# A change to a kernel

A Trainium2 kernel in Tile. Each change is traced through the code before it is run; then its result is given, and at the end why.

## The inputs

From the reference program:

~~~python
D_MODEL = 1024
BATCH = 1
SEQ = 1024
DEPTH = 1
DEC_BATCH = 8
DEC_SEQ = 1
PAST_LEN = 8192
PAGE_SIZE = 128
D_CONV = D_MODEL
CONV_A_WIDTH = 31
D_SSM = D_MODEL
SSM_HEAD_DIM = 64
SSM_HEADS = D_SSM // SSM_HEAD_DIM
SSM_GROUPS = 2
D_STATE = 128
SSM_CONV_WIDTH = 4
SSM_CHUNK = 128
D_XBC = D_SSM + 2 * SSM_GROUPS * D_STATE
D_MIX = D_CONV + D_SSM
D_IN = 2 * D_CONV + D_SSM + D_XBC + SSM_HEADS
D_FF = 2816
FFN_RES_WEIGHT = 0.5
NORM_EPS = 1e-5
kernel_name = "hybrid_conformerconv_ssd_macaron_step"
_first_inputs = setup_inputs
_narrow_inputs = setup_inputs
~~~

The reference program's inputs, by name, type and shape:

~~~text
x_prompt: float32 [1, 1024, 1024]
x_sample: float32 [8, 1, 1024]
state_conv_a: float32 [1, 8, 30, 1024]
state_conv_b: float32 [1, 8, 3, 1536]
state_ssm: float32 [1, 8, 16, 64, 128]
ffn1_norm: float32 [1, 1024]
ffn1_w_gate: float32 [1, 1024, 2816]
ffn1_w_up: float32 [1, 1024, 2816]
ffn1_w_down: float32 [1, 2816, 1024]
mix_norm: float32 [1, 1024]
w_in: float32 [1, 1024, 4624]
conv_dw_w: float32 [1, 31, 1024]
conv_dw_b: float32 [1, 1024]
conv_ln_g: float32 [1, 1024]
conv_ln_b: float32 [1, 1024]
ssm_conv_w: float32 [1, 4, 1536]
ssm_conv_b: float32 [1, 1536]
ssm_dt_bias: float32 [1, 16]
ssm_a_log: float32 [1, 16]
ssm_d: float32 [1, 16]
ssm_norm: float32 [1, 1024]
w_out: float32 [1, 2048, 1024]
ffn2_norm: float32 [1, 1024]
ffn2_w_gate: float32 [1, 1024, 2816]
ffn2_w_up: float32 [1, 1024, 2816]
ffn2_w_down: float32 [1, 2816, 1024]
final_norm: float32 [1024]
~~~

## The kernel

This version passes the check below. Parts that the changes do not touch are left out, as marked.

~~~python
import numpy as np
import concourse.bass as bass
import concourse.tile as tile
from concourse import mybir
F32 = mybir.dt.float32
F32R = mybir.dt.float32r
I32 = mybir.dt.int32
AF = mybir.ActivationFunctionType
ALU = mybir.AluOpType
P = 128
D_ = 1024
KT = 8
FF = 2816
NFT = FF // P
# ... lines 15 to 17 left out
WA = 31
WB = 4
EPS = 1e-5
NPR = 512
# ... lines 22 to 28 stand in the diff
_o = 0
for _n, _w in (
    ("ffn1_norm", 8), ("mix_norm", 8), ("ffn2_norm", 8), ("final_norm", 8),
    ("dw_w", 8 * WA), ("dw_b", 8), ("ln_g", 8), ("ln_b", 8),
    ("sc_w", 12 * WB), ("sc_b", 12), ("ssm_norm", 8), ("dskip", 8),
    ("dt_bias", 16), ("a_log", 16),
):
    _V[_n] = (_o, _w)
    _o += _w
# ... lines 38 to 43 stand in the diff
    n = 1
    for d in x.shape[1:]:
        n *= d
    return n
# ... lines 48 to 53 stand in the diff
        t, e = self.ready[name]
        return t + (eng.own if e is eng else LATENCY)
# ... lines 56 to 69 stand in the diff
    def note(self, eng, reads, write, cost):
        self.settle(reads, write)
        s = max(eng.t, self.used.get(write, 0.0), self.at(write, eng))
        for r in reads:
            s = max(s, self.at(r, eng))
        e = s + cost
        eng.t = eng.free(s, e)
        self.ready[write] = (e, eng)
        for r in reads:
            self.used[r] = max(self.used.get(r, 0.0), e)
    def can(self, eng, names, now, tol, but=None):
        if eng.t > now + eng.ahead:
            return False
        lim = max(eng.t, now) + tol if eng.ahead else now - MARGIN
        for q in self.late:
            if q is but:
                break
            if q[2] in names:
                return False
        return all(self.at(n, eng) <= lim for n in names)
    def pump(self, now):
        again = True
        while again:
            again = False
# ... lines 94 to 100 stand in the diff
    def __init__(self, clk, eng, cost, own, ahead):
        self.clk, self.eng, self.cost, self.own, self.ahead, self.t = clk, eng, cost, own, ahead, 0.0
    def free(self, s, e):
        return e
    def __getattr__(self, op):
        f = getattr(self.eng, op)
        def call(*a, **k):
            aps = [x for x in (*a, *k.values()) if hasattr(x, "shape")]
            out = k["out"] if "out" in k else a[0]
            self.clk.note(self, [named(x) for x in aps if x is not out], named(out), self.cost(op, aps, k))
            return f(*a, **k)
        return call
class Queue(Eng):
    line = 0.0
    def free(self, s, e):
        return s + 0.5
def cost_v(op, aps, k):
    return 0.07 + (0.0062 if op == "reciprocal" else 0.00104) * max(size(x) for x in aps) + 0.06 * any(hasattr(k.get(q), "shape") for q in ("scalar", "scalar1"))
class CostS:
    def __init__(self):
        self.table = None
    def __call__(self, op, aps, k):
        c = 0.095 + 0.00083 * size(k["out"]) + 0.0935 * sum(hasattr(k.get(q), "shape") for q in ("scale", "bias"))
# ... lines 124 to 138 left out
def body(tc, xt0, xt1, vec, tri, eye, hexp, wgu1, wgu2,
# ... lines 140 to 142 left out
    PS = bass.MemoryType.PSUM
    cons = tc.alloc_tile_pool(name="cons", bufs=1)
    wp = tc.alloc_tile_pool(name="wp", bufs=3)
# ... lines 146 to 148 left out
    pm = tc.alloc_tile_pool(name="pm", bufs=4, space=PS)
    px = tc.alloc_tile_pool(name="px", bufs=4, space=PS)
    dr = tc.alloc_tile_pool(name="dr", bufs=1, space=bass.MemoryType.DRAM)
    clk = Clock()
    V = Eng(clk, nc.vector, cost_v, 0.12, AHEAD_V)
    S = Eng(clk, nc.scalar, CostS(), 0.05, AHEAD_S)
    T = Eng(clk, nc.tensor, cost_t, 0.0, 0.0)
    D = Queue(clk, nc.sync, cost_d, 0.0, 0.0)
    A = Queue(clk, nc.scalar, cost_d, 0.0, 0.0)
    G = nc.gpsimd
    uid = [0]
    def store(out, in_):
        clk.defer(D, [in_], out, lambda: D.dma_start(out=out, in_=in_))
    def need(eng, *tiles, banks=0):
        return eng, [named(t) for t in tiles], banks
    def slot(n=SLOT, dt=F32, nm="s"):
        uid[0] += 1
        t = sp.tile([P, SLOT], dt, tag="slot", name=f"{nm}{uid[0]}")
        return t[:, :n]
    def tiny(n, nm="t", dt=F32, bufs=None):
        uid[0] += 1
        return tp.tile([P, n], dt, tag=f"tiny{nm}", name=f"{nm}{uid[0]}", bufs=bufs)
    banks = [[0.0, None] for _ in range(4)]
    def aux():
        uid[0] += 1
        t = px.tile([P, 512], F32, tag="aux", name=f"aux{uid[0]}")
        min((q for q in banks if q[1] is None), key=lambda q: q[0])[1] = t
        return t
    def drop(t):
        q = next(q for q in banks if q[1] is t)
        q[0], q[1] = clk.used.get(named(t), 0.0), None
# ... lines 180 to 197 stand in the diff
    def fmm(out, lhsT, rhs):
        T.matmul(out, lhsT, rhs, start=True, stop=True)
    def tr(out, in_, idn):
        T.transpose(out, in_, idn)
    vc = cons.tile([P, NV], F32, name="vc")
    D.dma_start(out=vc[:, :32], in_=vec[:, :32])
    def vv(nm, i=0, w=1):
        o = _V[nm][0] + i
        return vc[:, o:o + w]
# ... lines 207 to 215 left out
    def constants():
        D.dma_start(out=triu, in_=tri)
        D.dma_start(out=wdt_raw, in_=wdt)
        D.dma_start(out=sext[:, :WB - 1], in_=scb)
        yield need(S, wdt_raw)
        w3 = wdt_raw.rearrange("p (k m) -> p k m", k=KT)
        S.activation(out=wdt_hl[:, :, 0], in_=w3, func=AF.Copy)
        yield need(V, wdt_hl)
        V.tensor_tensor(out=wdt_hl[:, :, 1], in0=w3, in1=wdt_hl[:, :, 0].bitcast(F32), op=ALU.subtract)
        yield need(S, vc)
        S.activation(out=aneg, in_=vv("a_log", 0, 16), func=AF.Exp)
        yield need(V, aneg)
        V.tensor_scalar(out=aneg, in0=aneg, scalar1=-1.0, scalar2=None, op0=ALU.mult)
    uctx = cons.tile([P, KT, WA - 1], F32, name="uctx")
    xctx = cons.tile([P, 12, WB - 1], F32, name="xctx")
    hst = [cons.tile([P, 512], F32, name=f"hst{g}") for g in range(2)]
    xsp = [dr.tile([KT, P, NTOK[h]], F32, name=f"xsp{h}") for h in range(2)]
# ... lines 233 to 257 stand in the diff
        for k in range(nk):
            ah, al = acts[k]
            wh = hi[:, k * m:k * m + m]
            wl = lo[:, k * m:k * m + m]
            for j, (ww, aa) in enumerate(((wh, ah), (wh, al), (wl, ah))):
                for q, (c, n) in zip(ps, blocks or BLOCKS[h]):
                    T.matmul(q[:m, :n], ww, aa[:, c:c + n], start=k == 0 and j == 0, stop=k == nk - 1 and j == 2)
            if k % CHUNK == CHUNK - 1:
                run.step()
    def rsqrt_small(v, n):
# ... lines 268 to 270 left out
        V.tensor_scalar(out=t, in0=v.bitcast(I32), scalar1=1, scalar2=None, op0=ALU.logical_shift_right)
        V.tensor_scalar(out=y.bitcast(I32), in0=t, scalar1=-1, scalar2=0x5F3759DF, op0=ALU.mult, op1=ALU.add)
        for _ in range(3):
            V.scalar_tensor_tensor(out=a, in0=y, scalar=-0.5, in1=y, op0=ALU.mult, op1=ALU.mult)
            V.tensor_tensor(out=a, in0=a, in1=v, op=ALU.mult)
            V.scalar_tensor_tensor(out=y, in0=a, scalar=1.5, in1=y, op0=ALU.add, op1=ALU.mult)
        return y
    def rstd_stat(acc, n, dim):
        nch = -(-n // P)
        ps = aux()
# ... lines 281 to 284 left out
        V.tensor_scalar(out=v, in0=ps[:, :nch], scalar1=1.0 / dim, scalar2=EPS, op0=ALU.mult, op1=ALU.add)
        drop(ps)
        return rsqrt_small(v, nch)
    def spread(y, n):
        pb = [aux()]
# ... lines 290 to 295 left out
    def gather(pb, n, out, scale=1.0):
# ... lines 297 to 300 left out
    def rstd_task(acc, n, dim, out):
        yield need(T, acc, banks=1)
        y = rstd_stat(acc, n, dim)
        yield need(T, y, banks=1 + (n > NPR))
        pb = spread(y, n)
        yield need(S, *pb)
        gather(pb, n, out)
    def add_sq(acc, t, first):
# ... lines 309 to 312 left out
        S.activation(out=q, in_=t, func=AF.Square)
        clk.defer(V, [q], acc, lambda: V.tensor_tensor(out=acc, in0=acc, in1=q, op=ALU.add))
    def rms_task(st, h, gname, spill=None):
        n = NTOK[h]
        rs = slot(n, nm="rs")
        yield from rstd_task(st.acc, n, D_, rs)
        hn = []
        last = None
        for k in range(KT + 1):
            if k < KT:
                yield need(V, st.x[k], rs)
                t = slot(n, nm="hn")
                V.scalar_tensor_tensor(out=t, in0=st.x[k][:, :n], scalar=vv(gname, k), in1=rs, op0=ALU.mult, op1=ALU.mult)
                if spill:
                    store(spill[k], st.x[k][:, :n])
                st.x[k] = None
            if last is not None:
                yield need(S, last)
# ... lines 331 to 336 stand in the diff
        while len(st.x) < min(d + 2, KT):
            t = slot(NTOK[h], nm="x")
            D.dma_start(out=t, in_=src[len(st.x)])
# ... lines 340 to 350 stand in the diff
        def gate(f):
# ... lines 352 to 358 stand in the diff
            if late_norm:
                for q, o, r in each(ps, h, t, st.rs):
                    V.tensor_tensor(out=o, in0=q, in1=r, op=ALU.mult)
                S.activation(out=t, in_=t, func=AF.Silu)
            else:
                for q, o in each(ps, h, t):
                    S.activation(out=o, in_=q, func=AF.Silu)
            return ps
        def up(f):
            def go(w):
                cur["u"] = mmt(h)
                mm3(cur["u"], w, st.hn, h, KT)
            def post():
                t = cur.pop(("t", f))
                for q, o in each(cur.pop("u"), h, t):
                    V.tensor_tensor(out=o, in0=o, in1=q, op=ALU.mult)
                if late_norm:
                    V.tensor_tensor(out=t, in0=t, in1=st.rs, op=ALU.mult)
                hs[f] = split(t, h)
# ... lines 378 to 394 stand in the diff
                    add_sq(st.acc, st.x[d], d == 0)
# ... lines 396 to 402 stand in the diff
            c, m = ((0, TAIL), (TAIL, n - TAIL))[b]
            def go(w):
                if b == 0:
                    kept[d] = w
                cur["d"] = [mmt(1)[0]]
                mm3(cur["d"], kept[d], [hs[f0 + i] for i in range(nf)], h, nf, blocks=((c, m),))
            def post():
                o = st.x[d][:, c:c + m]
                V.scalar_tensor_tensor(out=o, in0=cur["d"][0][:, :m], scalar=0.5, in1=o, op0=ALU.mult, op1=ALU.add)
                if d == 0:
                    st.acc = slot(m, nm="acc")
# ... lines 414 to 422 stand in the diff
                out += [gate(done), up(done)]
                done += 1
            if last and gi == len(groups) - 1:
                out += [end(d, b) for b in range(2) for d in range(KT)]
            else:
                out += [down(gi, d) for d in range(KT)]
        return out
    def win_units(h, st, mx):
        def ready():
            return st.hn is not None
        n = NTOK[h]
        cur = {}
        def mmul(m, post):
# ... lines 436 to 442 stand in the diff
                for q, o in each(cur.pop(KT + i), h, sg):
                    S.activation(out=o, in_=q, func=AF.Sigmoid)
            def post_a():
                sg = cur["sg"]
# ... lines 447 to 449 left out
                else:
                    S.activation(out=u[:, :WA - 1], in_=uctx[:, i, :], func=AF.Copy)
                for q, o, r in each(cur.pop(i), h, u[:, WA - 1:], sg):
                    V.tensor_tensor(out=o, in0=r, in1=q, op=ALU.mult)
                if h == 0:
                    S.activation(out=uctx[:, i, :], in_=u[:, NPR:NPR + WA - 1], func=AF.Copy)
                else:
                    store(ca_p[i], u[:, NPR:NPR + WA - 1])
                mx.u.append(u)
            return [mmul(KT + i, post_b), mmul(i, post_a)]
        def dtu():
            def go(w):
                ps = cur["dt"] = mmt(h)
                for k, (ah, al) in enumerate(st.hn):
                    both = wdt_hl[:, k].rearrange("p j m -> p (j m)")
                    for j, (ww, aa) in enumerate(((both, ah), (both[:, :HEADS], al))):
                        for q, (c, w) in zip(ps, BLOCKS[h]):
                            T.matmul(q[:ww.shape[-1], :w], ww, aa[:, c:c + w], start=k == 0 and j == 0,
                                     stop=k == KT - 1 and j == 1)
                    run.step()
            def post():
# ... lines 471 to 477 stand in the diff
                r = slot(SLOT, nm="xr")
                if h == 0:
                    G.memset(r[:, :WB - 1], 0.0)
                else:
                    S.activation(out=r[:, :WB - 1], in_=xctx[:, i, :], func=AF.Copy)
                for q, o in each(ps, h, r[:, WB - 1:]):
                    S.activation(out=o, in_=q, func=AF.Copy)
                if h == 0:
                    S.activation(out=xctx[:, i, :], in_=r[:, NPR:NPR + WB - 1], func=AF.Copy)
                    S.activation(out=sext[:, WB - 1, i, :], in_=r[:, NPR + WB - 1:NPR + WB - 1 + NS], func=AF.Copy)
                else:
                    store(cb_p[i], r[:, NPR:NPR + WB - 1])
                run.add([taps(i, r)], True)
            return mmul(24 + i, post)
        def taps(i, r):
            yield need(S, r)
            y = slot(n, nm="xc")
            S.activation(out=y[:, :NPR], in_=r[:, :NPR], func=AF.Identity, scale=vv("sc_w", i * WB), bias=vv("sc_b", i))
            if h == 0:
                pr = tiny(NS * WB, "cs").rearrange("p (k b) -> p k b", b=NS)
                yield need(V, sext)
                V.tensor_tensor(out=pr, in0=sext[:, :, i], op=ALU.mult,
                                in1=vv("sc_w", i * WB, WB)[:, :, None].to_broadcast([P, WB, NS]))
# ... lines 501 to 504 left out
            for k in range(1, WB):
                yield need(V, y)
                V.scalar_tensor_tensor(out=y[:, :NPR], in0=r[:, k:k + NPR], scalar=vv("sc_w", i * WB + k),
                                       in1=y[:, :NPR], op0=ALU.mult, op1=ALU.add)
            del r
            yield need(S, y)
            S.activation(out=y, in_=y, func=AF.Silu)
# ... lines 512 to 515 left out
        def zu(i):
            def post():
                z = slot(n, nm="z")
                for q, o in each(cur.pop(16 + i), h, z):
                    S.activation(out=o, in_=q, func=AF.Silu)
                store(zsp[h][i], z)
                mx.z += 1
                if i == KT - 1:
                    st.hn = None
            return mmul(16 + i, post)
        out = []
        for i in range(KT):
            out += glu(i)
        out.append(dtu())
# ... lines 530 to 538 stand in the diff
                if j == 0:
                    reload(st, h, xsp[h], d)
                cur["p"] = mmt(h)
                mm3(cur["p"], w, mx.ysh if j else mx.yah, h, KT)
            def post():
                for q, o in each(cur["p"], h, st.x[d]):
                    V.tensor_tensor(out=o, in0=q, in1=o, op=ALU.add)
                if j:
# ... lines 547 to 562 stand in the diff
        nch = NCH + (h == 0)
        w = nch * HEADS
        yield need(T, mx.dtT, banks=1)
        ps = aux()
# ... lines 567 to 576 left out
        V.tensor_tensor(out=c3(x), in0=p4[:, :, 0], op=ALU.add,
                        in1=vv("dt_bias", 0, 16)[:, None, :].to_broadcast([P, nch, HEADS]))
        yield need(V, x)
        V.tensor_tensor(out=c3(x), in0=c3(x), in1=p4[:, :, 1], op=ALU.add)
        drop(ps)
        yield need(V, x)
        e = tl("de")
        V.scalar_tensor_tensor(out=e, in0=x, scalar=-1.0, in1=x, op0=ALU.mult, op1=ALU.max)
        yield need(S, e)
        S.activation(out=e, in_=e, func=AF.Exp, scale=-1.0)
        yield need(V, e)
        q = tl("dq")
        V.tensor_scalar(out=q, in0=e, scalar1=2.0, scalar2=None, op0=ALU.add)
# ... lines 590 to 592 left out
        V.tensor_tensor(out=e, in0=e, in1=q, op=ALU.mult)
        yield need(V, e)
        V.tensor_tensor(out=q, in0=e, in1=e, op=ALU.mult)
        yield need(V, q)
        p = tl("dp")
        V.tensor_scalar(out=p, in0=q, scalar1=1.0 / 17, scalar2=None, op0=ALU.mult)
# ... lines 599 to 601 left out
        V.tensor_scalar(out=x, in0=x, scalar1=0.0, scalar2=None, op0=ALU.max)
        V.scalar_tensor_tensor(out=p, in0=p, scalar=1.0, in1=e, op0=ALU.add, op1=ALU.mult)
        yield need(V, p)
        mx.dt = tl("dt")
        V.scalar_tensor_tensor(out=mx.dt, in0=p, scalar=2.0, in1=x, op0=ALU.mult, op1=ALU.add)
        yield need(V, mx.dt)
        mx.a = tl("da")
        V.tensor_tensor(out=c3(mx.a), in0=c3(mx.dt), op=ALU.mult,
                        in1=aneg[:, None, :].to_broadcast([P, nch, HEADS]))
        mx.dtT = None
        W = NCH * HEADS
        yield need(T, mx.a, banks=1)
# ... lines 614 to 618 left out
        S.activation(out=acsT[:W], in_=ps[:W, :P], func=AF.Copy)
        store(acsd[h].rearrange("c h t -> (c h) t"), acsT[:W])
        mx.cd = tiny(W, "cd", bufs=1)
        S.activation(out=mx.cd, in_=ps[:, P:P + W], func=AF.Copy)
        drop(ps)
        yield need(T, acsT, banks=1)
# ... lines 625 to 627 left out
        mx.acs = tiny(W, "acs", bufs=1)
        S.activation(out=mx.acs, in_=ps[:, :W], func=AF.Copy)
        drop(ps)
        yield need(V, mx.acs)
        mx.dte = tiny(W, "dte", bufs=1)
        V.tensor_tensor(out=mx.dte, in0=mx.cd, in1=mx.acs, op=ALU.subtract)
        yield need(S, mx.dte)
        S.activation(out=mx.dte, in_=mx.dte, func=AF.Exp)
        S.activation(out=mx.cd, in_=mx.cd, func=AF.Exp)
    def ssd_steps(h, mx):
        def loads(k):
# ... lines 639 to 645 left out
            if h or c:
                ee = rp.tile([P, 4, P], F32, tag="ee", name=f"ee{h}{k}")
                for j in range(2):
                    src = acsd[h][c, g * 8:g * 8 + 8].rearrange("(t j) i -> j t i", j=2)[j]
                    D.dma_start(out=ee[j * HD:(j + 1) * HD], in_=src[None].to_broadcast([HD, 4, P]))
            return ab, ee
        def chunk(k, ab, ee):
# ... lines 653 to 709 left out
            src = yp
# ... lines 711 to 721 left out
            else:
                yield need(V, yo, ee)
                src = slot(512, nm="t1")
# ... lines 725 to 746 left out
    def sample_steps(mx):
        n = NTOK[0]
        o = NCH * HEADS
        yield need(T, mx.dt, mx.a, banks=1)
        ps = aux()
        for j, src in enumerate((mx.dt, mx.a)):
# ... lines 753 to 764 left out
        pb = aux()
# ... lines 766 to 769 left out
        S.activation(out=bc[:NS], in_=pb[:NS], func=AF.Copy)
# ... lines 771 to 780 left out
        S.activation(out=da.rearrange("p (t b) -> p t b", t=KT), in_=ps3[:, :, 1], func=AF.Exp)
# ... lines 782 to 789 left out
        todo = [(g, bh, t) for g in range(2) for bh in range(2) for t in range(g * 4, g * 4 + 4)]
# ... lines 791 to 833 left out
        mx.ya = []
# ... lines 835 to 887 left out
        mx.sum = acc
    def ln_steps(h, mx):
# ... lines 890 to 892 left out
        mx.sum = None
        yield need(T, acc, banks=1 + (h == 0))
        mu = slot(n, nm="mu")
        pb = [aux()]
# ... lines 897 to 912 left out
        rs = slot(n, nm="rs")
# ... lines 914 to 921 left out
    def gate_steps(h, mx):
# ... lines 923 to 941 left out
        for g in range(2):
            rs = slot(n, nm="rs")
# ... lines 944 to 948 left out
    def mix_tasks(h, mx, other):
# ... lines 950 to 960 left out
        def gate():
            yield lambda: mx.ssd_done and (h == 1 or mx.sample_done)
            del mx.xs[KT:]
            yield from gate_steps(h, mx)
            mx.gate_done = True
            yield lambda: other.ffns > h and mx.ya_ready
            mx.ysh = []
            for i in range(KT):
                yield need(S, mx.xs[i])
                mx.ysh.append(split(mx.xs[i], h))
                mx.xs[i] = None
            mx.ys_ready = True
# ... lines 973 to 983 left out
    def final_task(st, acc, yt, c, n, direct=False):
        yield need(T, acc, banks=1)
        y = rstd_stat(acc, n, D_)
        yield need(T, y, banks=1 + (n > NPR))
        pb = spread(y, n)
        rs = pb[0][:, :min(n, NPR)]
        if not direct:
            rs = slot(n, nm="rs")
# ... lines 992 to 1001 left out
    class Runner:
        def __init__(self):
            self.tasks = []
            self.first = []
        def add(self, gens, urgent=False):
            (self.first if urgent else self.tasks).extend([None, g] for g in gens)
        def one(self, tol):
            for tasks in (self.first, self.tasks):
                for tk in tasks:
                    q = tk[0]
                    if callable(q) and not q():
                        continue
                    if isinstance(q, tuple) and not (clk.can(q[0], q[1], T.t, tol) and spare(q[2], T.t)):
                        continue
# ... lines 1016 to 1021 left out
        def step(self):
            clk.pump(T.t)
            while self.one(0.0) or self.one(TOL):
                clk.pump(T.t)
        def until(self, ready):
            tries = 0
            while not ready():
                self.step()
# ... lines 1030 to 1070 stand in the diff
        m.dt_done = m.ssd_done = m.sample_done = m.gate_done = m.ya_ready = m.ys_ready = False
    run = Runner()
    def act(fn):
        return ("act", fn)
# ... lines 1075 to 1086 stand in the diff
        sb.x = []
        for k in range(KT):
            t = slot(NTOK[1], nm="x")
            D.dma_start(out=t, in_=xt1[k])
            sb.x.append(t)
    def first_norm_b():
        load_b()
        def go():
            sb.acc = slot(NTOK[1], nm="acc")
            for k in range(KT):
                yield need(S, sb.x[k])
                add_sq(sb.acc, sb.x[k], k == 0)
            yield from rms_task(sb, 1, "ffn1_norm")
        run.add([go()])
    prog = f1a[:6] + [act(first_norm_b)] + f1a[6:] + [start_norm(sa, 0, "mix_norm")] + f1b[:LEAD]
    prog += [act(lambda: run.add(mix_tasks(0, mx[0], sb)))] + win_units(0, sa, mx[0])
# ... lines 1103 to 1112 stand in the diff
        sa.rs = slot(n, nm="rs")
        sa.late = True
        raw = wp.tile([P, 1024], F32, tag="raw", name="wr0", bufs=RAWS)
# ... lines 1116 to 1130 stand in the diff
            sa.hn.append(split_scaled(sa.x[k], 0, vv("ffn1_norm", k)))
            if k < 2:
                c = slice(k * 512, (k + 1) * 512)
                S.activation(out=hi[:, c], in_=raw[:, c], func=AF.Copy)
                V.tensor_tensor(out=lo[:, c], in0=raw[:, c], in1=hi[:, c].bitcast(F32), op=ALU.subtract)
            if k > 1:
                clk.settle([named(sa.acc)], None)
                add_sq(sa.acc, sa.x[k - 2], k == 2)
        ws = {0: (hi, lo), 1: parts(1, raws.pop(1))}
        for k in (KT - 2, KT - 1):
            add_sq(sa.acc, sa.x[k], False)
        clk.settle([named(ws[1][1])], None)
        clk.settle([named(sa.acc)], None)
        def first_norm():
            yield from rstd_task(sa.acc, n, D_, sa.rs)
# ... lines 1146 to 1184 stand in the diff
SAMPLE_LATE = True
CHUNK = 1
AHEAD_V = 1.3
AHEAD_S = 1.3
# ... lines 1189 to 1191 left out
def prep(inputs):
# ... lines 1193 to 1196 left out
    def tT(a):
        return np.ascontiguousarray(a.T.reshape(-1, P, a.shape[0]))
# ... lines 1199 to 1201 left out
    def cols(v):
        return v.reshape(-1, P).T
    parts = [cols(g[n]) for n in ("ffn1_norm", "mix_norm", "ffn2_norm", "final_norm")]
    parts.append(g["conv_dw_w"].T.reshape(KT, P, WA).transpose(1, 0, 2).reshape(P, -1))
    parts += [cols(g[n]) for n in ("conv_dw_b", "conv_ln_g", "conv_ln_b")]
    parts.append(g["ssm_conv_w"].T.reshape(12, P, WB).transpose(1, 0, 2).reshape(P, -1))
    parts += [cols(g["ssm_conv_b"]), cols(g["ssm_norm"]), cols(np.repeat(g["ssm_d"], HD))]
# ... lines 1209 to 1216 left out
    for i in (1, 2):
        gt = ktile(g[f"ffn{i}_w_gate"])
        up = ktile(g[f"ffn{i}_w_up"])
        d[f"wgu{i}"] = np.ascontiguousarray(np.stack([gt, up], 2))
        d[f"wd{i}"] = ktile(g[f"ffn{i}_w_down"])
    d["win"] = ktile(g["w_in"][:, :36 * P])
    wdt = g["w_in"][:, 36 * P:]
    d["wdt"] = np.ascontiguousarray(wdt.reshape(KT, P, HEADS).transpose(1, 0, 2).reshape(P, -1))
    d["wout"] = ktile(g["w_out"]).reshape(KT, P, 2, 1024)
# ... lines 1226 to 1229 left out
OUTS = {
    "yt0": (KT, P, NTOK[0]), "yt1": (KT, P, NTOK[1]),
# ... lines 1232 to 1234 left out
def post(r):
    y0 = r["yt0"].reshape(D_, -1).T
    y1 = r["yt1"].reshape(D_, -1).T
    c = np.ascontiguousarray
    return (
        c(np.concatenate([y0[:NPR], y1], 0)[None]),
        c(y0[NPR:][:, None, :]),
        c(r["ca_p"].reshape(D_, WA - 1).T[None, None]),
        c(r["cb_p"].reshape(-1, WB - 1).T[None, None]),
        c(r["st_p"].T.reshape(HEADS, HD, P)[None, None]),
        c(r["ca_s"].reshape(D_, WA - 1, NS).transpose(2, 1, 0)[None]),
        c(r["cb_s"].transpose(3, 1, 2, 0).reshape(NS, WB - 1, -1)[None]),
        c(r["st_s"].transpose(2, 1, 0, 3).reshape(NS, HEADS, HD, P)[None]),
    )
# ... lines 1249 to 1255 stand in the diff
        args[k] = nc.dram_tensor(k, a.shape, mybir.dt.from_np(a.dtype), kind="ExternalInput").ap()
    for k, s in OUTS.items():
        args[k] = nc.dram_tensor(k, s, F32, kind="ExternalOutput").ap()
    with tile.TileContext(nc) as tc:
        body(tc, **args)
    r = _run(nc, [arrays], core_ids=[0])
    return post({k: np.array(r.results[0][k]) for k in OUTS})
~~~

## The check

Each version is built for the chip and then run in the instruction-level simulator with its race detector on. The run must end, and the outputs must be finite and agree with the reference within bounds. A version can fail by a data race, a semaphore race, a deadlock, NaN or inf, wrong values, a read of memory that it has not written, or a refusal by the build. The simulator fills memory that was never written with NaN and refuses most reads of bytes that still belong to an earlier tile. Tile gives a tile its slot at its first write; tiles of one tag take their slots in the order in which the code first writes them, while other ready work may be reordered; a deadlock over slots is found when the kernel is built.

## Change 1, to the kernel above

~~~diff
--- before.py
+++ after.py
@@ -22,7 +22,7 @@
 NTOK = (NPR + NS, NPR)
 BLOCKS = (((0, 260), (260, 260)), ((0, 512),))
 GROUPS = (6, 5, 5, 6)
-GROUPS_LAST = (6, 6, 6, 4)
+GROUPS7 = (3, 4, 4, 4, 3, 4)
 SLOT = 552
 NCH = 4
 _V = {}
@@ -38,6 +38,12 @@
 NV = _o
 class State:
     pass
+class Unit:
+    def __init__(self, src, cols, go, post, ready, own=False, fill=None, free=1):
+        self.src, self.cols, self.go, self.post, self.ready = src, cols, go, post, ready
+        self.own, self.fill = own, fill
+        self.free = free if fill else int(src is not None)
+        self.rings = 1 if fill else 2 * (src is not None and not own)
 def named(x):
     return (getattr(x, "tensor", None) or x).name
 def size(x):
@@ -48,6 +54,7 @@
 class Clock:
     def __init__(self):
         self.ready, self.used, self.late = {}, {}, []
+        self.count, self.turn = 0, None
     def at(self, name, eng):
         if name not in self.ready:
             return 0.0
@@ -56,14 +63,18 @@
     def reuse(self, new, old):
         self.used[named(new)] = max(self.used.get(named(old), 0.0), self.ready.get(named(old), (0.0,))[0])
     def defer(self, eng, reads, write, fn):
-        self.late.append((eng, [named(r) for r in reads], named(write), fn))
+        self.late.append((eng, [named(r) for r in reads], named(write), fn, self.count))
+        self.count += 1
+    def emit(self, q):
+        was, self.turn = self.turn, q[4]
+        q[3]()
+        self.turn = was
     def settle(self, reads, write):
         i = 0
         while i < len(self.late):
-            eng, r, w, fn = self.late[i]
-            if w in reads or w == write or write in r:
-                self.late.pop(i)
-                fn()
+            _, r, w, _, at = self.late[i]
+            if (w in reads or w == write or write in r) and (self.turn is None or at < self.turn):
+                self.emit(self.late.pop(i))
                 i = 0
             else:
                 i += 1
@@ -94,7 +105,7 @@
             for q in self.late:
                 if self.can(q[0], q[1] + [q[2]], now, 0.0, q):
                     self.late.remove(q)
-                    q[3]()
+                    self.emit(q)
                     again = True
                     break
 class Eng:
@@ -180,18 +191,15 @@
     def spare(n, now):
         return sum(q[1] is None and q[0] <= now for q in banks) >= n
     mms = []
+    def bank():
+        uid[0] += 1
+        t = pm.tile([P, 512], F32, tag="mm", name=f"mm{uid[0]}")
+        if len(mms) >= 4:
+            clk.reuse(t, mms.pop(0))
+        mms.append(t)
+        return t
     def mmt(h, side=False):
-        uid[0] += 1
-        if side:
-            return [aux() for _ in BLOCKS[h]]
-        out = []
-        for b in range(len(BLOCKS[h])):
-            t = pm.tile([P, 512], F32, tag="mm", name=f"mm{uid[0]}_{b}")
-            if len(mms) >= 4:
-                clk.reuse(t, mms.pop(0))
-            mms.append(t)
-            out.append(t)
-        return out
+        return [aux() if side else bank() for _ in BLOCKS[h]]
     def each(ps, h, *tiles):
         for q, (c, n) in zip(ps, BLOCKS[h]):
             yield (q[:, :n], *(t[:, c:c + n] for t in tiles))
@@ -233,25 +241,19 @@
     zsp = [dr.tile([KT, P, NTOK[h]], F32, name=f"zsp{h}") for h in range(2)]
     acsd = [dr.tile([NCH, HEADS, P], F32, name=f"acsd{h}") for h in range(2)]
     bcd = dr.tile([4, NS, P], F32, name="bcd")
-    def split(t, h):
-        n = NTOK[h]
+    def split(t, h, n=None):
+        n = n or NTOK[h]
         hi = slot(n, F32R, "hi")
         lo = slot(n, F32R, "lo")
         S.activation(out=hi, in_=t[:, :n], func=AF.Copy)
         clk.defer(V, [t, hi], lo, lambda: V.tensor_tensor(out=lo, in0=t[:, :n], in1=hi.bitcast(F32), op=ALU.subtract))
         return hi, lo
-    def split_scaled(t, h, scale, late=False):
+    def split_scaled(t, h, scale):
         n = NTOK[h]
         hi = slot(n, F32R, "hi")
         lo = slot(n, F32R, "lo")
         S.activation(out=hi, in_=t[:, :n], func=AF.Copy, scale=scale)
-        def rest():
-            V.scalar_tensor_tensor(out=lo, in0=t[:, :n], scalar=scale, in1=hi.bitcast(F32), op0=ALU.mult,
-                                   op1=ALU.subtract)
-        if late:
-            clk.defer(V, [t, hi], lo, rest)
-        else:
-            rest()
+        V.scalar_tensor_tensor(out=lo, in0=t[:, :n], scalar=scale, in1=hi.bitcast(F32), op0=ALU.mult, op1=ALU.subtract)
         return hi, lo
     def mm3(ps, w, acts, h, nk, m=P, blocks=None):
         hi, lo = w
@@ -331,6 +333,35 @@
                 hn.append(split(last, h))
             last = t
         st.hn = hn
+    def norm7(st, h, gname, rs, whole):
+        n = NTOK[h]
+        m = n // 2
+        st.hn7, tt = [None] * KT, []
+        for k in range(KT // 2):
+            ts = []
+            for j in (k, k + KT // 2):
+                yield need(V, st.x[j], rs)
+                t = slot(n, nm="hn")
+                V.scalar_tensor_tensor(out=t, in0=st.x[j][:, :n], scalar=vv(gname, j), in1=rs, op0=ALU.mult, op1=ALU.mult)
+                yield need(S, t)
+                st.hn7[j] = split(t, h, n if whole or j > k else m)
+                ts.append(t)
+            up, dn = ts
+            a, b = slot(n, nm="t12"), slot(n, nm="t34")
+            yield need(V, up, dn)
+            V.tensor_tensor(out=a[:, :m], in0=up[:, m:], in1=up[:, :m], op=ALU.subtract)
+            V.tensor_tensor(out=b[:, :m], in0=dn[:, m:], in1=up[:, m:], op=ALU.subtract)
+            yield need(V, a)
+            V.tensor_tensor(out=a[:, m:], in0=dn[:, m:], in1=a[:, :m], op=ALU.subtract)
+            yield need(V, a)
+            V.tensor_tensor(out=b[:, m:], in0=dn[:, :m], in1=a[:, m:], op=ALU.subtract)
+            both = []
+            for t in (a, b):
+                yield need(S, t)
+                both.append(split(t, h))
+            tt.append(both)
+            del ts, up, dn, a, b, t
+        st.tt = tt
     def reload(st, h, src, d):
         if d == 0:
             st.x = []
@@ -340,11 +371,11 @@
             st.x.append(t)
     def always():
         return True
-    def ffn_units(h, st, wgu, wd, late_norm=False, rows=None, last=None):
-        groups = GROUPS_LAST if last else GROUPS
+    def ffn_units(h, st, wgu, wd, late_norm=False, rows=None, last=None, plain=None):
+        groups = GROUPS if plain is None else GROUPS7
         starts = [sum(groups[:g]) for g in range(len(groups))]
         def ready():
-            return st.hn is not None and st.normed
+            return st.hn is not None
         n = NTOK[h]
         hs = {}
         cur = {}
@@ -352,7 +383,7 @@
             def go(w, side=False):
                 cur["g", f] = mmt(h, side)
                 mm3(cur["g", f], w, st.hn, h, KT)
-            return (wgu[f][:, 0, :], 1024, go, lambda: post_gate(f), ready)
+            return Unit(wgu[f][:, 0, :], 1024, go, lambda: post_gate(f), ready)
         def post_gate(f):
             t = cur["t", f] = slot(n, nm="sg")
             ps = cur.pop(("g", f))
@@ -378,17 +409,21 @@
                 if f == NFT - 1:
                     st.hn = None
                     st.ffns += 1
-            return (wgu[f][:, 1, :], 1024, go, post, ready)
+            return Unit(wgu[f][:, 1, :], 1024, go, post, ready)
         def down(gi, d):
             f0, nf = starts[gi], groups[gi]
             def go(w):
                 if rows is not None and gi == 0:
                     reload(st, h, rows, d)
-                cur["d"] = mmt(h)
+                side = cur["side"] = plain is not None and h == 0 and spare(2, T.t)
+                cur["d"] = mmt(h, side)
                 mm3(cur["d"], w, [hs[f0 + i] for i in range(nf)], h, nf)
             def post():
                 for q, o in each(cur["d"], h, st.x[d]):
                     V.scalar_tensor_tensor(out=o, in0=q, scalar=0.5, in1=o, op0=ALU.mult, op1=ALU.add)
+                if cur["side"]:
+                    for q in cur["d"]:
+                        drop(q)
                 if gi == len(groups) - 1:
                     if d == 0:
                         st.acc = slot(n, nm="acc")
@@ -396,7 +431,7 @@
                 if d == KT - 1:
                     for i in range(nf):
                         hs.pop(f0 + i)
-            return (wd[d][:, f0 * P:(f0 + nf) * P], nf * P, go, post, always)
+            return Unit(wd[d][:, f0 * P:(f0 + nf) * P], nf * P, go, post, always)
         kept = {}
         def end(d, b):
             f0, nf = starts[-1], groups[-1]
@@ -414,9 +449,114 @@
                 add_sq(st.acc, o, d == 0)
                 if d == KT - 1 and b == 0:
                     last(c, m)
-            return (None if b else wd[d][:, f0 * P:(f0 + nf) * P], nf * P, go, post, always, True)
+            return Unit(None if b else wd[d][:, f0 * P:(f0 + nf) * P], nf * P, go, post, always, own=True)
+        def seven(f):
+            m = n // 2
+            c = {}
+            def prod(j, pb, new):
+                def acts():
+                    if j in (1, 2, 3):
+                        o = m if j == 3 else 0
+                        return [[t[:, o:o + m] for t in st.hn7[k + 4 * (j > 1)]] for k in range(4)]
+                    o = m if j in (4, 6) else 0
+                    return [[t[:, o:o + m] for t in both[j in (4, 7)]] for both in st.tt]
+                def go(w):
+                    if new:
+                        c[pb] = bank()
+                    hi, lo = w
+                    for k, (ah, al) in enumerate(acts()):
+                        wh, wl = hi[:, k * P:(k + 1) * P], lo[:, k * P:(k + 1) * P]
+                        for i, (ww, aa) in enumerate(((wh, ah), (wh, al), (wl, ah))):
+                            T.matmul(c[pb][:, :m], ww, aa, start=new and k + i == 0, stop=k == 3 and i == 2,
+                                     skip_group_check=True)
+                        run.step()
+                return go
+            def add(a, b, op=ALU.subtract):
+                t = slot(512, nm="ws")
+                clk.defer(V, [a, b], t, lambda: V.tensor_tensor(out=t, in0=a, in1=b, op=op))
+                return t
+            def fill(j):
+                def go(raw):
+                    if j == 1:
+                        c["g"] = raw
+                    if j == 5:
+                        g, u = c["g"], raw
+                        c["u"] = u
+                        c[5] = add(u[:, :512], u[:, 512:], ALU.add)
+                        c[6] = add(c[5], g[:, :512])
+                        c[3] = add(g[:, 512:], c[6])
+                        c[7] = add(g[:, :512], u[:, :512])
+                    if j in (1, 2):
+                        return c["g"][:, (j - 1) * 512:j * 512]
+                    return c.pop("u")[:, 512:] if j == 4 else c.pop(j)
+                return go
+            def copy(pb, nm, o):
+                if nm not in c:
+                    c[nm] = slot(2 * m, nm=nm)
+                S.activation(out=c[nm][:, o:o + m], in_=c[pb][:, :m], func=AF.Copy)
+            def post(j):
+                if j == 1:
+                    copy("x", "pa", 0)
+                elif j == 5:
+                    copy("y", "pa", m)
+                elif j == 2:
+                    c["t"] = slot(n, nm="sg")
+                    V.tensor_tensor(out=c["t"][:, :m], in0=c.pop("z")[:, :m], in1=c["pa"][:, :m], op=ALU.add)
+                elif j == 6:
+                    copy("x", "pb", 0)
+                elif j == 3:
+                    t = c["t"]
+                    V.tensor_tensor(out=t[:, m:], in0=c.pop("y")[:, :m], in1=c["pb"][:, :m], op=ALU.add)
+                    S.activation(out=t, in_=t, func=AF.Silu)
+                elif j == 7:
+                    V.tensor_tensor(out=c["pb"][:, m:], in0=c["x"][:, :m], in1=c.pop("pa")[:, m:], op=ALU.add)
+                else:
+                    t = c.pop("t")
+                    V.tensor_tensor(out=t[:, :m], in0=t[:, :m], in1=c.pop("x")[:, :m], op=ALU.mult)
+                    V.tensor_tensor(out=t[:, m:], in0=t[:, m:], in1=c.pop("pb")[:, m:], op=ALU.mult)
+                    hs[f] = split(t, h)
+                    c.clear()
+                    if f == NFT - 1:
+                        st.hn = st.hn7 = st.tt = None
+                        st.ffns += 1
+            def unit(j, pb, new=False):
+                src = {1: wgu[f][:, 0, :], 5: wgu[f][:, 1, :]}.get(j)
+                return Unit(src, 1024, prod(j, pb, new), lambda: post(j), lambda: st.tt is not None, fill=fill(j),
+                            free=2 * (j == 4))
+            return {1: unit(1, "x", True), 5: unit(5, "y", True), 2: unit(2, "z", True), 6: unit(6, "x"),
+                    3: unit(3, "y"), 7: unit(7, "x"), 4: unit(4, "x")}
+        def sevens():
+            out, todo, old = [], [], None
+            ends = {f0 + nf - 1: gi for gi, (f0, nf) in enumerate(zip(starts, groups))}
+            def downs(k):
+                for _ in range(min(k, len(todo))):
+                    out.append(todo.pop(0))
+            for f in range(plain, NFT):
+                u = seven(f)
+                out.append(u[1])
+                if old:
+                    out.append(old[7])
+                out.extend((u[5], u[2]))
+                if old:
+                    out.append(old[4])
+                    if f - 1 in ends:
+                        todo += [down(ends[f - 1], d) for d in range(KT)]
+                out.extend((u[6], u[3]))
+                left = min(e for e in ends if e >= f) - f + 1
+                downs(-(-len(todo) // left))
+                old = u
+            out.append(old[7])
+            downs(len(todo))
+            return out + [old[4]]
         out = []
         done = 0
+        if plain is not None:
+            for f in range(plain):
+                out += [gate(f), up(f)]
+            out += sevens()
+            if last:
+                return out + [end(d, b) for b in range(2) for d in range(KT)]
+            return out + [down(len(groups) - 1, d) for d in range(KT)]
         for gi, (f0, nf) in enumerate(zip(starts, groups)):
             want = min(NFT, f0 + nf + 1)
             while done < want:
@@ -436,7 +576,7 @@
             def go(w):
                 cur[m] = mmt(h)
                 mm3(cur[m], w, st.hn, h, KT)
-            return (win[m], 1024, go, post, ready)
+            return Unit(win[m], 1024, go, post, ready)
         def glu(i):
             def post_b():
                 sg = cur["sg"] = slot(n, nm="sig")
@@ -471,7 +611,7 @@
                 mx.dtT = slot(n, nm="dtT")
                 for q, o in each(cur.pop("dt"), h, mx.dtT):
                     S.activation(out=o[:2 * HEADS], in_=q[:2 * HEADS], func=AF.Copy)
-            return (None, 0, go, post, ready)
+            return Unit(None, 0, go, post, ready)
         def xbc(i):
             def post():
                 ps = cur.pop(24 + i)
@@ -530,9 +670,8 @@
         out += [xbc(i) for i in range(12)]
         out += [zu(i) for i in range(KT)]
         return out
-    def wout_units(h, st, mx, late_norm=None):
+    def wout_units(h, st, mx):
         n = NTOK[h]
-        hn = []
         cur = {}
         def unit(d, j):
             def go(w):
@@ -547,16 +686,12 @@
                     if d == 0:
                         st.acc = slot(n, nm="acc")
                     add_sq(st.acc, st.x[d], d == 0)
-                    if late_norm:
-                        hn.append(split_scaled(st.x[d], h, vv(late_norm, d), True))
                 if d == KT - 1:
-                    if j and late_norm:
-                        st.hn, st.normed = hn, False
                     if j:
                         mx.ysh = None
                     else:
                         mx.yah = None
-            return (wout[d][:, j, :], 1024, go, post, lambda: (mx.ya_ready, mx.ys_ready)[j])
+            return Unit(wout[d][:, j, :], 1024, go, post, lambda: (mx.ya_ready, mx.ys_ready)[j])
         return [unit(d, j) for j in range(2) for d in range(KT)]
     def dt_steps(h, mx):
         n = NTOK[h]
@@ -1030,41 +1165,47 @@
                 T.t += 0.1
                 tries += 1
                 assert tries < 10000, (self.first, self.tasks)
-    raws_used, parts_used = [], []
+    raws_used, parts_used = [], dict(hi=[], lo=[])
     def weights(i):
-        src, cols = units[i][0], units[i][1]
-        if src is None:
-            return None
+        u = units[i]
         raw = wp.tile([P, 1024], F32, tag="raw", name=f"wr{i}", bufs=RAWS)
         if len(raws_used) >= RAWS:
             old = raws_used.pop(0)
             clk.reuse(raw, old)
         raws_used.append(raw)
-        D.dma_start(out=raw[:, :cols], in_=src)
+        D.dma_start(out=raw[:, :u.cols], in_=u.src)
         return raw
     def parts(i, raw):
+        u = units[i]
+        if u.fill:
+            a = u.fill(raw)
+            w = ring("hi" if halves[0] % 2 else "lo", f"ww{i}")
+            halves[0] += 1
+            hi, lo = w[:, :512], w[:, 512:]
+            clk.defer(S, [a], hi, lambda: S.activation(out=hi, in_=a, func=AF.Copy))
+            clk.defer(V, [a, hi], lo, lambda: V.tensor_tensor(out=lo, in0=a, in1=hi.bitcast(F32), op=ALU.subtract))
+            return hi, lo
         if raw is None:
             return None
-        cols = units[i][1]
-        if len(units[i]) > 5:
+        cols = u.cols
+        if u.own:
             hi, lo = slot(cols, F32R, "wh"), slot(cols, F32R, "wl")
         else:
-            hi, lo = ring_parts(i)
+            hi, lo = ring("hi", f"wh{i}"), ring("lo", f"wl{i}")
         S.activation(out=hi[:, :cols], in_=raw[:, :cols], func=AF.Copy)
         clk.defer(V, [raw, hi], lo, lambda: V.tensor_tensor(out=lo[:, :cols], in0=raw[:, :cols],
                                                             in1=hi[:, :cols].bitcast(F32), op=ALU.subtract))
         return hi, lo
-    def ring_parts(i):
-        hi = wp.tile([P, 1024], F32R, tag="hi", name=f"wh{i}")
-        lo = wp.tile([P, 1024], F32R, tag="lo", name=f"wl{i}")
-        if len(parts_used) >= 3:
-            for t, old in zip((hi, lo), parts_used.pop(0)):
-                clk.reuse(t, old)
-        parts_used.append((hi, lo))
-        return hi, lo
+    halves = [0]
+    def ring(tag, nm):
+        t = wp.tile([P, 1024], F32R, tag=tag, name=nm)
+        if len(parts_used[tag]) >= 3:
+            clk.reuse(t, parts_used[tag].pop(0))
+        parts_used[tag].append(t)
+        return t
     sa, sb = State(), State()
     sa.ffns = sb.ffns = 0
-    sa.normed = sb.normed = True
+    sa.tt = sb.tt = None
     mx = [State(), State()]
     for m in mx:
         m.u, m.xs, m.xn, m.z, m.dtT = [], [None] * 12, 0, 0, None
@@ -1075,12 +1216,12 @@
     f1a = ffn_units(0, sa, wgu1, wd1, late_norm=True)
     f1b = ffn_units(1, sb, wgu1, wd1, rows=xt1)
     f2a = ffn_units(0, sa, wgu2, wd2, rows=xsp[0])
-    f2b = ffn_units(1, sb, wgu2, wd2, late_norm=True,
+    f2b = ffn_units(1, sb, wgu2, wd2, plain=0,
                     last=lambda c, m: run.add([final_task(sb, sb.acc, yt1, c, m)]))
     def late_norm_b():
         rs = slot(NTOK[1], nm="rs")
         yield from rstd_task(sb.acc, NTOK[1], D_, rs)
-        sb.rs, sb.normed = rs, True
+        yield from norm7(sb, 1, "ffn2_norm", rs, False)
     def start_norm(st, h, g):
         return act(lambda: run.add([rms_task(st, h, g, spill=xsp[h])], True))
     def load_b():
@@ -1103,10 +1244,10 @@
     prog += f1b[LEAD:]
     prog += [start_norm(sb, 1, "mix_norm")] + wout_units(0, sa, mx[0])
     prog += [start_norm(sa, 0, "ffn2_norm"), act(lambda: run.add(mix_tasks(1, mx[1], sa)))] + win_units(1, sb, mx[1])
-    prog += f2a[:-8] + wout_units(1, sb, mx[1], "ffn2_norm")
+    prog += f2a[:-8] + wout_units(1, sb, mx[1])
     prog += [act(lambda: run.add([late_norm_b()], True))] + f2a[-8:]
     prog += [act(lambda: run.add([final_task(sa, sa.acc, yt0, 0, NTOK[0])]))] + f2b
-    units = [u for u in prog if u[0] is None or not isinstance(u[0], str)]
+    units = [u for u in prog if isinstance(u, Unit)]
     with tc.manual_schedule():
         n = NTOK[0]
         sa.acc, sa.x, sa.hn = slot(n, nm="acc"), [slot(n, nm="x") for _ in range(KT)], []
@@ -1116,15 +1257,17 @@
         hi = wp.tile([P, 1024], F32R, tag="hi", name="wh0")
         lo = wp.tile([P, 1024], F32R, tag="lo", name="wl0")
         raws_used.append(raw)
-        parts_used.append((hi, lo))
+        parts_used["hi"].append(hi)
+        parts_used["lo"].append(lo)
         S.activation(out=dummy, in_=ones[:, :1], func=AF.Copy)
         for k in range(KT):
             D.dma_start(out=sa.x[k], in_=xt0[k])
             if k < 2:
-                D.dma_start(out=raw[:, k * 512:(k + 1) * 512], in_=units[0][0][:, k * 512:(k + 1) * 512])
+                D.dma_start(out=raw[:, k * 512:(k + 1) * 512], in_=units[0].src[:, k * 512:(k + 1) * 512])
             if k == 4:
                 raws = {1: weights(1)}
         raws[2] = weights(2)
+        loaded = 2
         D.dma_start(out=ident, in_=eye)
         D.dma_start(out=vc[:, 32:], in_=vec[:, 32:])
         for k in range(KT):
@@ -1146,39 +1289,49 @@
             sa.late = False
             yield from constants()
         run.add([first_norm()], True)
-        i = 0
+        i, made, held = 0, 1, 1
         for u in prog:
-            if isinstance(u[0], str):
+            if isinstance(u, tuple):
                 u[1]()
                 continue
             if ws[i] is not None:
                 clk.settle([named(ws[i][1])], None)
-            for j in range(max(raws, default=i + 2) + 1, min(i + RAWS + 1, len(units))):
-                raws[j] = weights(j)
-            if i + 2 < len(units):
-                ws[i + 2] = parts(i + 2, raws.pop(i + 2))
-            run.until(u[4])
+            while True:
+                j = loaded + 1
+                while j < len(units) and units[j].src is None:
+                    j += 1
+                if j < len(units) and held < (RAWS if units[j].fill else RAWS - 1):
+                    raws[j], loaded, held = weights(j), j, held + 1
+                    continue
+                j = made + 1
+                if j < len(units) and j <= i + 6 and (j <= loaded or units[j].src is None) and (
+                        sum(v.rings for v in units[i:j + 1]) <= 6):
+                    ws[j], made = parts(j, raws.pop(j, None)), j
+                    held -= units[j].free
+                    continue
+                break
+            run.until(u.ready)
             if i == 2:
-                u[2](ws.pop(i), True)
+                u.go(ws.pop(i), True)
                 run.until(lambda: not sa.late)
                 for v in units[:2]:
-                    v[3]()
-                for q in u[3]():
+                    v.post()
+                for q in u.post():
                     drop(q)
             else:
-                u[2](ws.pop(i))
+                u.go(ws.pop(i))
                 if i > 2:
-                    u[3]()
+                    u.post()
             i += 1
         run.until(lambda: not run.tasks and not run.first)
         clk.settle([named(yt1)], None)
         for _ in final_task(sb, sb.acc, yt1, TAIL, NTOK[1] - TAIL, direct=True):
             pass
         while clk.late:
-            clk.late.pop(0)[3]()
+            clk.emit(clk.late.pop(0))
     for p_ in (dr, px, pm, tp, rp, sp, wp, cons):
         p_.release()
-SLOTS = 63
+SLOTS = 70
 LEAD = 4
 RAWS = 4
 TAIL = 256
@@ -1249,7 +1402,7 @@
 def kernel(**inputs):
     import concourse.bacc as _bacc
     from concourse.bass_utils import run_bass_kernel_spmd as _run
-    nc = _bacc.Bacc("TRN2", target_bir_lowering=False, num_devices=1)
+    nc = _bacc.Bacc("TRN2", target_bir_lowering=False, num_devices=1, dynamic_dma_scratch_size=1024)
     arrays = {k: np.ascontiguousarray(v) for k, v in prep(inputs).items()}
     args = {}
     for k, a in arrays.items():
~~~

### Trace

1. The hunks, in order.
 - `GROUPS7` replaces `GROUPS_LAST`. `Unit` replaces the tuples, with `rings`, `free`, `fill`.
 - `Clock` gains `count`, `turn`, `emit`; `settle` is filtered by age.
 - `bank()` makes one "mm" PSUM tile. `split` takes `n`; `split_scaled` loses `late`.
 - `norm7` writes `hn7` and `tt` in tag "slot".
 - `seven`/`sevens` compute gate and up by seven products in half-width banks x, y, z.
 - `wout_units` loses its late norm.
 - `parts`, `ring` and the main loop change how "raw", "hi", "lo" are handed out.
 - `SLOTS` goes 63 to 70; `dynamic_dma_scratch_size=1024`.

2. Is the seven-product algebra right? Let G1, G2, U1, U2 be the K halves of the weights, and X1, X2 the K halves of the input with token halves a, b (m = 256). `fill` gives c5 = U1+U2, c6 = c5-G1, c3 = G2-c6, c7 = G1-U1. `norm7` gives T1 = X1b-X1a in `a[:, :m]`, T2 = X2b-T1 in `a[:, m:]`, T3 = X2b-X1b in `b[:, :m]`, and X2a-T2 in `b[:, m:]`. `acts` picks X1a for 1, X2a for 2, X2b for 3, `b[:, m:]` for 4, T1 for 5, T2 for 6, T3 for 7.
 Outputs: gate a = P1+P2; gate b = P5+P3 plus (P1+P6); up b = P1+P6+P7 plus P5; up a = P1+P6+P7+P4. The last sign is plus because `b[:, m:]` is negated. These are Winograd's four results.

3. Do the posts take those sums at the right moments? Bank x runs 1, 6, 7, 4. `copy("x","pa",0)` takes P1, then `copy("x","pb",0)` takes P1+P6. Post 7 writes `pb[:, m:]` from x plus `pa[:, m:]`, which is P5. Post 3 adds y to `pb[:, :m]`; 6 precedes 3. Post 4 multiplies the silu halves by x and `pb[:, m:]`. For f=0 the order is 1, 5, 2, 6, 3, then 1', 7, 5', 2', 4. Every name exists before it is popped.

4. Does a bank survive being read and then accumulated into? `start=new and k + i == 0` is true only for the first matmul of 1, 5 or 2. The Trainium skill's PSUM page says `last_mm` has no observable effect and allows a synchronised read in the middle of a group. No other group shares the bank, so its bits stay set. Tile orders the ScalarE read against the next matmul. Each product covers the same 256 columns.

5. Can four "mm" banks hold this? At 2', live are x of f-1, and x, y, z of f: four. The z read follows at once in post 2, then 4 ends the old x. A `down` at h=1 needs one bank, when at most the current x is still pending. The lifetimes are not first-in first-out, but slots come from a free pool; `mms` feeds only the timing model. Four suffice.

6. Do `hi`/`lo` rings overrun? Limit: `sum(v.rings ...) <= 6`, three tiles per tag. Fills alternate tags and a down takes one of each: five fills give at most 3, three fills plus a down 3, one fill plus two downs 3. The tile reused belongs to a unit before i, whose matmuls are already written. Closed.

7. Raw tiles: at f=0, `g`,`u` and at f=1 `g'`,`u'` make `held` 4. `parts` for product 4 subtracts 2, and the loop may then load g'' and u'' while the `U2` copy is only deferred. Is that a slot deadlock? The load on the SP queue waits for u to be released; u's readers go on ScalarE and VectorE and wait on u's own earlier load, not on g''. They sit on other queues, so no cycle shows. Downs stop at `RAWS - 1`; with two raws held, one down at a time can load, so units keep flowing.

8. Does deferred order hold? hi and lo of a fill share one tile name. The VectorE entry reads that name and the ScalarE entry is older, so `at < self.turn` emits it first. `settle` outside `emit` has `turn` None and takes all. c6 reads c5, which is older. A later in-place entry can no longer jump ahead of an earlier one. A matmul settles both halves of its weights.

9. Input writers: `split(t, h, n if whole or j > k else m)` writes only 256 columns for k in 0..3. Only product 1 reads these, at `o = 0`, so nothing unwritten is read. `st.x` is read by all of `norm7` before `tt` is set, and downs that update x come behind units gated on `tt`.

10. Groups: 3+4+4+4+3+4 = 22. Ends are 2, 6, 10, 14, 17, 21. The first five become downs, and the last goes to `end` with f0 = 18 and nf = 4, 512 columns. At f=3, eight downs spread two per f over four. The downs before the final 7 empty the list. `hs[f-1]` is set in post 4, before its downs.

11. Slots: at the worst of `norm7`, `hn7` 16, `tt` 16, working 4, both x sets 16, `hs` of the other half 12, rs, acc and squares about 4: near 68 of 70. Weight sums for f=0 can add four near the last downs, when the working tiles or `hs` may be gone. It is tight, and no cycle can be shown from the printed lines. In steady state 40, plus up to 16 for `hs` and about 9, stays below 70.

12. Space: seven slots of 2208 bytes are 15456; shrinking the scratch from 16384 to 1024 gives 15360. The growth is 96 bytes over. The other pools are left out, so the total cannot be formed. The only visible GpSimd use is memset, and DMAs go from SP and ScalarE, so the small scratch is not starved by printed lines.

13. Forecast: the riskiest new access is the accumulation into x after it is read; the single `start` and Tile's ordering close it. What remains is tightness in slots and 96 bytes. The version is expected to pass, with a slot deadlock the likeliest failure.

Verdict before the run: it passes the check (chance of passing: 74 in 100).

### Result

The version deadlocked.

~~~text
DeadlockException: Deadlock detected!
Tile wr531_22575 (needed by I-22576, InstDMACopy from kernel.py::122) is waiting for a slot of tag 'raw' of pool 'wp' (bufs=4); all of that tag's slots are held by wr519_22365, wr528_22533, wr529_22568, wr530_22570.
If the tiles on a line above must be live at the same time, raise bufs= for their tag or give some of them another tag.
  line 1412, in kernel: with tile.TileContext(nc) as tc:
~~~

## Trying a fix

Step 7 raised this deferral and wrongly dismissed it. By unit order, wr519 is the last `U`, wr528 to wr531 are `end` weights. At i = 524 `parts(527)` only defers the `U2` copy, yet `held -= units[j].free` releases two raws. Loads 529 and 530 follow, then `parts(528)` and load 531, while wr519 still has an unwritten reader. `end` units have `rings` 0, so at i = 525 `parts(531)` writes its ScalarE copy at once, likely ahead of that deferred copy: copy 531 waits for load 531, load 531 for wr519, wr519 for a copy behind copy 531. Deferred VectorE readers of freed raws have the same slip. Before each load the repair must write the oldest freed readers, so that at most four raws have unwritten ones; the loop covers every unit kind.

~~~diff
--- before.py
+++ after.py
@@ -1291,4 +1291,5 @@
         run.add([first_norm()], True)
         i, made, held = 0, 1, 1
+        opened, freed = [], []
         for u in prog:
             if isinstance(u, tuple):
@@ -1302,4 +1303,6 @@
                     j += 1
                 if j < len(units) and held < (RAWS if units[j].fill else RAWS - 1):
+                    while len(freed) > RAWS - 1 - held:
+                        clk.settle([], named(freed.pop(0)))
                     raws[j], loaded, held = weights(j), j, held + 1
                     continue
@@ -1307,5 +1310,11 @@
                 if j < len(units) and j <= i + 6 and (j <= loaded or units[j].src is None) and (
                         sum(v.rings for v in units[i:j + 1]) <= 6):
-                    ws[j], made = parts(j, raws.pop(j, None)), j
+                    wr = raws.pop(j, None)
+                    ws[j], made = parts(j, wr), j
+                    if wr is not None:
+                        (opened if units[j].fill else freed).append(wr)
+                    if units[j].fill:
+                        for _ in range(units[j].free):
+                            freed.append(opened.pop(0))
                     held -= units[j].free
                     continue
~~~

Before load 531, `held` is 2, so one freed raw may keep deferred readers: wr528. `settle` writes those of wr519 first, and each later load gets a slot whose readers already stand before it. `opened` pairs G and U in order, since product 4 of one f precedes that of the next. No tile is added. The new risk is changed timing where slots are tight, about 64 to 67 of 70 near the end, or a later fault hidden so far. Chance of passing: 77 in 100.

The patched version passed the check.

The pass confirms that writing pending raw readers before the load cures the deadlock; it does not prove that copy 531 was what blocked `wr519`, since the moment at which `pump` writes the `U2` copy rests on cost lines that are partly left out. The patched version was not run on a chip. The change stays whole. Given up is some freedom of `pump` to choose when the deferred readers of raw tiles go out, the `lo` entries of plain weights among them; the part for plain weights was not tested alone. "64 to 67 of 70" is a guess resting on left-out lines.

## Why change 1 failed

A raw tile's slot comes free only through readers that the build can reach, and `held` has to count the tile until they are written or certain to be written in time. Tile's slots are taken at the first write, by the check's text. Before the change, `clk.settle([named(ws[i][1])], None)` wrote unit i's deferred read before the load of unit i+4.

On a chip. The build stops while the instructions are being ordered, so no program exists and nothing reaches a chip.

The trace in hindsight. Step 7 reached the place and closed it wrongly: "They sit on other queues, so no cycle shows." It noted that product 4 subtracts 2 while the `U2` copy is "only deferred", then treated that copy as already standing in its queue. A deferred entry is a Python closure; until `emit` runs, its instruction has no place on ScalarE, and an instruction that waits for the new load can be written in front of it.

Step 7 worked on f=0 and f=1 and never reached the last products and the `end` units, where the build stopped. There step 6's ring limit no longer holds back `parts`, because `end` units take their weights from tag "slot". Writing out the code order of loads, copies and closures at that boundary would have shown that load 531 can be written before the `U2` copy. Step 13 feared a deadlock over slots, but on step 11's tag "slot", not "raw".

To carry over. When a hand-kept count decides when the next tile of a tag is loaded, check that the old tile's last reader is written before that load, or that nothing written ahead of that reader can wait for the load. An entry in a deferred list promises neither.
